# A change to a kernel

A Trainium2 kernel in Tile. Each change is traced through the code before it is run; then its result is given, and at the end why.

## The inputs

From the reference program:

~~~python
D_MODEL = 2048
BATCH = 1
SEQ = 256
DEPTH = 2
D_FOURIER = D_MODEL // 2
FOURIER_GROUPS = 8
FOURIER_GROUP_DIM = D_FOURIER // FOURIER_GROUPS
V_HEAD_DIM = 128
D_ATTN = D_MODEL // 2
N_HEADS = D_ATTN // V_HEAD_DIM
QK_NOPE_DIM = 128
QK_ROPE_DIM = 64
QK_HEAD_DIM = QK_NOPE_DIM + QK_ROPE_DIM
Q_LORA_RANK = D_MODEL // 4
KV_LORA_RANK = D_MODEL // 8
D_MIX = D_FOURIER + D_ATTN
IN_SPLITS = (D_FOURIER, D_FOURIER, Q_LORA_RANK, KV_LORA_RANK, QK_ROPE_DIM, D_ATTN)
D_IN = sum(IN_SPLITS)
ROPE_THETA = 10000.0
Q_BLOCK = 128
NORM_EPS = 1e-6
DEEPNORM_ALPHA = (2 * DEPTH) ** 0.25
DEEPNORM_BETA = (8 * DEPTH) ** -0.25
DEPTH_2 = 1
N_META = 16
POOL_WIDTH = D_MODEL // 2
POOL_WINDOWS = (2, 4, 8, 16)
N_POOL_GROUPS = len(POOL_WINDOWS)
POOL_GROUP_DIM = POOL_WIDTH // N_POOL_GROUPS
CONV_WIDTH = D_MODEL // 2
CONV_KERNEL = 31
D_FF = 4 * D_MODEL
IN_COLS = POOL_WIDTH + 2 * CONV_WIDTH + 2 * D_MODEL
RMS_EPS = 1e-6
LN_EPS = 1e-5
_drawn_inputs = setup_inputs
def setup_inputs(seed=0):
    out = dict(first_inputs(seed))
    for name, value in second_inputs(seed + 1).items():
        if name != "x":
            out[name + "_2"] = value
    return out
def setup_inputs(seed=0):
    import zlib
    import numpy as np
    out = dict(_drawn_inputs(seed))
    spreads = {}
    factors = {'b_ada': 6.314,
     'q_norm': 8.0,
     'w_q_b': 3.469,
     'kv_norm': 8.0,
     'b_dw_2': 3.34,
     'conv_ln_b_2': 6.497}
    for name, (base, spread) in spreads.items():
        noise = np.random.default_rng([zlib.crc32(name.encode()), seed]).standard_normal(out[name].shape)
        drawn = base * np.exp(spread * noise) if base else spread * noise
        out[name] = __import__('jax').numpy.asarray(drawn.astype(out[name].dtype))
    for name, factor in factors.items():
        out[name] = (out[name] * factor).astype(out[name].dtype)
    return out
~~~

## The kernel

This version passes the check below. Parts that the changes do not touch are left out, as marked.

~~~python
import math
from collections import deque
from contextlib import ExitStack
import numpy as np
import concourse.bass as bass
import concourse.tile as tile
from concourse import mybir
from concourse._compat import with_exitstack
F32 = mybir.dt.float32
F32R = mybir.dt.float32r
I32 = mybir.dt.int32
AF = mybir.ActivationFunctionType
ALU = mybir.AluOpType
AX = mybir.AxisListType
PSUM = bass.MemoryType.PSUM
D = 2048
T = 256
KT = D // 128
H = 8
NM = 16
TM = T + NM
QK_SCALE = 1.0 / math.sqrt(192)
ALPHA = 4.0 ** 0.25
TWO_PI = 2.0 * math.pi
LAG = 2
RAW_BUFS = 5
TAIL = 4
V_QN, V_KVN, V_PS, V_BDW, V_CG, V_CB, V_GMIX, V_GMLP = 0, 8, 12, 20, 28, 36, 44, 60
V_ROWS = 76
C_ID, C_ROT, C_DUP, C_DUPS, C_FREQ, C_SGN = 0, 128, 256, 384, 512, 513
C_COLS = 514
class Stream:
    def __init__(self, nc, raw_pool, hl_pool):
        self.nc, self.raw_pool, self.hl_pool = nc, raw_pool, hl_pool
        self.dmas, self.pieces = [], []
        self.n_dma = self.n_split = 0
        self.raw, self.ready = {}, deque()
    def push(self, src, shape, pieces):
        self.dmas.append((src, shape))
        for p in pieces:
            self.pieces.append((len(self.dmas) - 1, p))
    def dma_to(self, n):
        while self.n_dma < min(n, len(self.dmas)):
            src, shape = self.dmas[self.n_dma]
            size = int(np.prod(shape))
            raw = self.raw_pool.tile([128, 2048], F32, name="raw", tag="raw")[:, :size]
# ... lines 47 to 56 left out
            self.n_dma += 1
    def split(self):
        i, fn = self.pieces[self.n_split]
        self.dma_to(i + RAW_BUFS)
        got = fn(self.raw[i])
        if got is not None:
            self.ready.append(got)
        self.n_split += 1
    def advance(self, n=LAG):
        while len(self.ready) < n and self.n_split < len(self.pieces):
            self.split()
    def take(self, ahead=True):
        self.advance(1)
        got = self.ready.popleft()
        if ahead:
            self.advance()
        return got
@with_exitstack
def body(ctx: ExitStack, tc: tile.TileContext, a: dict):
    nc = tc.nc
    out = a["out"]
    pool = lambda name, bufs, **kw: ctx.enter_context(tc.tile_pool(name=name, bufs=bufs, **kw))
    const = pool("const", 1)
    raw_p = pool("raw", RAW_BUFS)
    hl_p = pool("hl", LAG + 1)
    x_p = pool("x", 1)
    t2_p = pool("t2", 38)
    t1_p = pool("t1", 7)
    b8_p = pool("b8", 4)
    sm_p = pool("sm", 4)
    psm = pool("psm", 6, space=PSUM)
    pss = pool("pss", 2, space=PSUM)
    act, dve, pe, gps = nc.scalar, nc.vector, nc.tensor, nc.gpsimd
    def t2(dt=F32R, name="t2"):
        return t2_p.tile([128, 2, TM], dt, name=name, tag="t2")
    def t1():
        return t1_p.tile([128, TM], F32, name="t1", tag="t1")
    def b8():
        return b8_p.tile([128, 8 * (TM + 14)], F32, name="b8", tag="b8")
    def sm(w=1, dt=F32):
        return sm_p.tile([128, 4], dt, name="sm", tag="sm", bufs=20)[:, :w]
    def bank(side=False):
        if side:
            return pss.tile([128, 512], F32, name="bs", tag="bs")
        return psm.tile([128, 512], F32, name="bm", tag="bm")
    def flat(t):
        return t.rearrange("p a t -> p (a t)")
    def tt(o, i0, i1, op, eng=None):
        (eng or dve).tensor_tensor(out=o, in0=i0, in1=i1, op=op)
    def stt(o, i0, s, i1, op0, op1, eng=None):
        (eng or dve).scalar_tensor_tensor(out=o, in0=i0, scalar=s, in1=i1, op0=op0, op1=op1)
    def ts(o, i0, s1, op0, s2=None, op1=None, eng=None):
        if op1 is None:
            (eng or dve).tensor_scalar(out=o, in0=i0, scalar1=s1, scalar2=None, op0=op0)
        else:
            (eng or dve).tensor_scalar(out=o, in0=i0, scalar1=s1, scalar2=s2, op0=op0, op1=op1)
    def split(hi, lo, src):
        act.copy(out=hi, in_=src)
        tt(lo, src, hi.bitcast(F32), ALU.subtract)
    def mm(o, l, r, start, stop):
        pe.matmul(o, l, r, start=start, stop=stop)
    def mm3(o, lh, ll, rh, rl, start, stop):
        mm(o, lh, rh, start, False)
        mm(o, lh, rl, False, False)
        mm(o, ll, rh, False, stop)
    def rsqrt(o, v, np_=128):
        w = v.shape[-1]
        new = (lambda dt=F32: sm(w, dt)) if w <= 4 else (lambda dt=F32: t1_p.tile([128, TM], dt, name="t1", tag="t1")[:, :w])
# ... lines 125 to 139 left out
    S = Stream(nc, raw_p, hl_p)
    def hl(n, wide=False):
        if wide:
            return flat(t2(name="hi"))[:, :n], flat(t2(name="lo"))[:, :n]
        return (
            hl_p.tile([128, 768], F32R, name="hi", tag="hi")[:, :n],
            hl_p.tile([128, 768], F32R, name="lo", tag="lo")[:, :n],
        )
    def piece(k, c=slice(None), wide=False):
        def fn(raw):
            src = raw[:, k, c]
            h, l = hl(src.shape[-1], wide)
            split(h, l, src)
            return h, l
        return fn
    def plain(w, k0, nk, c0, n):
        src = w[k0 * 128:(k0 + nk) * 128, c0:c0 + n].rearrange("(k p) n -> p k n", p=128)
        S.push(src, [nk, n], [piece(k) for k in range(nk)])
    def blocks(w, k0, k1, c0, n):
        nk = min(4, 2048 // n, k1 - k0)
        return [lambda k=k: plain(w, k, nk, c0, n) for k in range(k0, k1, nk)]
    def blocks_B(w, k0, tail=0):
        got = []
        for hf in range(2):
            for k in range(0, KT, 2):
                src = w[(k0 + k) * 128:(k0 + k + 2) * 128, hf * 1024:(hf + 1) * 1024].rearrange("(k p) n -> p k n", p=128)
                pcs = [piece(kk, slice(nb * 512, nb * 512 + 512), hf == 1 and k + kk >= KT - tail)
                       for kk in range(2) for nb in range(2)]
                got.append(lambda src=src, pcs=pcs: S.push(src, [2, 1024], pcs))
        return got
    def wq_piece(k):
        def fn(raw):
            h, l = hl(768)
            for o, s0, w in ((0, 0, 128), (512, 128, 64)):
                src = raw[:, k].rearrange("p (h e) -> p h e", h=4)[:, :, s0:s0 + w]
                hv = h[:, o:o + 4 * w].rearrange("p (h e) -> p h e", h=4)
                lv = l[:, o:o + 4 * w].rearrange("p (h e) -> p h e", h=4)
                split(hv, lv, src)
            return h, l
        return fn
    def proj_blocks(l, hf):
        got = []
        for k in (0, 2):
            src = a["w_q_b"][l][k * 128:(k + 2) * 128, hf * 768:(hf + 1) * 768].rearrange("(k p) n -> p k n", p=128)
            got.append(lambda src=src: S.push(src, [2, 768], [wq_piece(0), wq_piece(1)]))
        for q in (0, 1):
            src = a["w_kv_b"][l][:, hf * 1024 + q * 512:hf * 1024 + (q + 1) * 512].rearrange("(k p) n -> p k n", p=128)
            got.append(lambda src=src: S.push(src, [2, 512], [piece(0), piece(1)]))
        return got
    W_IN_GROUPS = [
# ... lines 190 to 197 left out
    def group_cols(g):
        c, tiles = [], 0
        for key in g[1]:
            m = 64 if key[0] == "kr" else 128
            c.append((tiles, m, key))
            tiles += m
        return c, tiles
    cst = const.tile([128, C_COLS], F32, name="cst")
    ident = cst[:, C_ID:C_ID + 128]
    ones = const.tile([128, 128], F32, name="ones")
    vcol = const.tile([128, V_ROWS], F32, name="vcol")
    cact = const.tile([128, KT], F32, name="cact")
    hcg = const.tile([128, 16], F32, name="hcg")
    dft = const.tile([128, 2, 256], F32R, name="dft")
    cosT = const.tile([128, T], F32, name="cosT")
    sinT = const.tile([128, T], F32, name="sinT")
    modc = [const.tile([128, 2, KT], F32, name=f"modc{l}") for l in range(2)]
    x = [x_p.tile([128, D], F32, name=f"x{t}") for t in range(2)]
    def vc(base, i):
        return vcol[:, base + i:base + i + 1]
    def fin_pair(b, m):
        def fin(o):
            t = t1()
            act.copy(out=t[:m, :T], in_=b[:m, T:2 * T])
            tt(o, b[:m, :T], t[:m, :T], ALU.add)
        return fin
    def gemm_T(tiles, kts, mov, consume, mode="pair", before=None, pump=None):
        banks = {}
        for ki, k in enumerate(kts):
# ... lines 227 to 244 left out
            if pump is not None:
                pump()
    def gemm_B(kts, st, consume, before=None, pump=None, tail=0, after_half=None):
        for hf in range(2):
            banks = {}
            def go(ki, nb, h, l, toks):
                xs = st(kts[ki])
                first, last = ki == 0, ki == len(kts) - 1
                for tk in toks:
                    if first:
                        banks[tk, nb] = bank()
                    s = slice(tk * 128, tk * 128 + 128)
                    mm3(banks[tk, nb], xs[:, 0, s], xs[:, 1, s], h, l, first, last)
                    if last:
                        consume(hf, tk, nb, banks[tk, nb])
# ... lines 260 to 278 left out
        def __init__(self):
            self.q = deque()
        def add(self, g):
            self.q.append(g)
        def pump(self, n=1):
            while self.q and n:
                try:
                    next(self.q[0])
                    n -= 1
                except StopIteration:
                    self.q.popleft()
        def drain(self):
            while self.q:
                self.pump()
    side = Side()
    def ln_stats(tk, st, p):
        dve.bn_stats(out=st[:, p], in_=x[tk][:, p * 512:(p + 1) * 512])
    def ln_finish(st, eps):
        mv = sm(2)
        dve.bn_aggr(out=mv, in_=st)
        v = sm()
        ts(v, mv[:, 1:2], eps, ALU.add)
        r = sm()
        rsqrt(r, v)
        return mv[:, 0:1], r
    def norm_x(tk):
        st = stats_tile()
        for p in range(4):
            ln_stats(tk, st, p)
        mu, r = ln_finish(st, 1e-6)
        for p in range(4):
            t = flat(t2(F32, name="xh"))[:, :512]
            ts(t, x[tk][:, p * 512:(p + 1) * 512], mu, ALU.subtract, r, ALU.mult)
            pieces[tk, p] = t
    def stats_tile():
        return sm_p.tile([128, 4, 6], F32, name="st", tag="st", bufs=3)
    pieces = {}
    def transposes(j):
        b = bank(side=True)
        for kk in range(2):
            kt = 2 * j + kk
            for tk in range(2):
                src = pieces[tk, kt // 4][:, (kt % 4) * 128:(kt % 4 + 1) * 128]
                o = kk * 256 + tk * 128
                pe.transpose(b[:, o:o + 128], src, ident)
        return b
    def ada_reduce_cols(acc, n, dst):
        b = bank(side=True)
        for i in range(n):
            mm(b[:, i:i + 1], acc[:, i * 128:(i + 1) * 128], ones[:, 0:1], True, True)
        dve.tensor_copy(dst, b[:, :n])
    def ada_reduce_rows(acc, dst):
        for i in range(4):
            b = bank(side=True)
            mm(b, ones, acc[:, i * 512:(i + 1) * 512], True, True)
            act.copy(out=dst[:, i * 512:(i + 1) * 512], in_=b)
    def acc_tile(l, part):
        acc = b8()[:, :D]
        gps.memset(acc, 0.0)
        gps.dma_start(out=acc[0:1, :], in_=a["b_ada"][l:l + 1, part * D:(part + 1) * D])
        return acc
    ADA0_DVE = 320
    ADA_DVE = 1152
    def ada_add(acc, raw, kt, on_pool):
        w = cact[:, kt:kt + 1]
        if on_pool:
            act.activation(out=raw, in_=raw, func=AF.Identity, scale=w)
            tt(acc, acc, raw, ALU.add, eng=gps)
        else:
            stt(acc, raw, w, acc, ALU.mult, ALU.add)
    class AdaPart:
        def __init__(self, l, part, done):
            self.l, self.part, self.done, self.acc = l, part, done, None
        def blocks(self):
            got = []
            for kt in range(KT):
                src = a["w_ada"][self.l][kt * 128:(kt + 1) * 128, self.part * D:(self.part + 1) * D]
                def fn(raw, kt=kt):
                    if kt == 0:
                        ada_finish()
                        self.acc = acc_tile(self.l, self.part)
                    for c, on_pool in ((slice(0, ADA_DVE), False), (slice(ADA_DVE, D), True)):
                        ada_add(self.acc[:, c], raw[:, c], kt, on_pool)
                    if kt == KT - 1:
                        finished.append(self)
                got.append(lambda src=src, fn=fn: S.push(src, [D], [fn]))
            return got
    finished = deque()
    def ada_finish():
        while finished:
            p = finished.popleft()
            p.done(p.acc)
    gate = {}
    def gate_done(l):
        def fn(acc):
            gate[l] = b8()[:, :D]
            ada_reduce_rows(acc, gate[l])
        return fn
    def mod_done(l, part):
        def fn(acc):
            ada_reduce_cols(acc, KT, modc[l][:, part, :])
            if part == 1:
                ts(modc[l][:, 1, :], modc[l][:, 1, :], 1.0, ALU.add)
        return fn
    cs, fold_pending = {}, deque()
    def cs_piece(raw):
        for st in range(2):
            for tab in range(2):
                t = t2(name="cs")
                split(t[:, 0, :T], t[:, 1, :T], raw[:, st, tab])
                cs[st, tab] = t
    def fmix_piece(g0):
        def fn(raw):
            h, l = flat(t2(name="fh"))[:, :512], flat(t2(name="fl"))[:, :512]
            split(h, l, raw)
            fold_pending.append((g0, h, l))
        return fn
    def fourier_blocks(l, g0):
        got = []
        if g0 == 0:
            src = a["dfts"].rearrange("(s p) t n -> p s t n", p=128)
            got.append(lambda: S.push(src, [2, 2, T], [cs_piece]))
        wsrc = a["w_fmix"][l][g0:g0 + 4].rearrange("g c d -> c g d")
        got.append(lambda: S.push(wsrc, [4, 128], [lambda raw: fmix_piece(g0)(raw.rearrange("p g d -> p (g d)"))]))
        return got
    def layer(l, after_x):
        zz = {}
# ... lines 406 to 408 left out
        AB = {}
        u2 = {}
        kr = {}
        def ztile(i):
            if i // 2 not in zp:
                zp[i // 2] = t2(F32, name="zz")
            return zp[i // 2][:, i % 2, :T]
        def mk_z(i, full):
            th = t1()
            act.activation(out=th[:, :T], in_=full, func=AF.Tanh, scale=0.5)
            o = ztile(i)
            stt(o, th[:, :T], 1.0, full, ALU.add, ALU.mult)
            zz[i] = o
        def mk_u(g, full):
            t = t2(name="u2")
            split(t[:, 0, :T], t[:, 1, :T], full)
            u2[g] = t
        def mk_kr(full):
            b = bank(side=True)
            mm(b[:, :T], cst[:64, C_DUP:C_DUP + 128], full, True, True)
            b2 = bank(side=True)
            mm(b2[:, :T], cst[:64, C_DUPS:C_DUPS + 128], full, True, True)
            m1 = t1()
            m2 = t1()
            tt(m1[:, :T], b[:, :T], cosT, ALU.mult)
            tt(m2[:, :T], b2[:, :T], sinT, ALU.mult)
            r = t1()
            tt(r[:, :T], m1[:, :T], m2[:, :T], ALU.add)
            for e in range(2):
                t = t2(name="kr")
                gps.memset(t[:, :, :T].bitcast(F32), 0.0)
                s = slice(64 * e, 64 * e + 64)
                split(t[s, 0, :T], t[s, 1, :T], r[s, :T])
                kr[e] = t
        cf = {}
        def ctile(i):
            if i // 2 not in cf:
                cf[i // 2] = t2(F32, name="cf")
            return cf[i // 2][:, i % 2, :T]
        def rms_gen():
# ... lines 449 to 451 left out
            for i in range(6):
                sq[i] = t1()
                act.activation(out=sq[i][:, :T], in_=ctile(i), func=AF.Square)
            for ci, (i0, n) in enumerate(nt.values()):
                for tk in range(2):
# ... lines 457 to 466 left out
            for ci in range(2):
                for tk in range(2):
                    d = t1()
                    ts(d[:, :128], ones, r[:, 2 * ci + tk:2 * ci + tk + 1], ALU.mult)
                    o = ci * 256 + tk * 128
                    mm(b[:, o:o + 128], d[:, :128], ident, True, True)
            yield
            for i in range(6):
# ... lines 475 to 478 left out
                c2[i] = t2(name="c2")
                split(c2[i][:, 0, :T], c2[i][:, 1, :T], t[:, :T])
                if i % 2:
                    yield
        def fold(g0, h, lo):
            for gp in range(2):
                b = bank(side=True)
                for tab in range(2):
                    s = slice(gp * 256, gp * 256 + 256)
                    c = slice(tab * 128, tab * 128 + 128)
                    mm3(b[:, tab * 256:(tab + 1) * 256], dft[:, 0, c], dft[:, 1, c], h[:, s], lo[:, s], True, True)
                v = b.rearrange("p (t g d) -> p t g d", t=2, g=2)
                for g in range(2):
                    t = t2(name="AB")
                    split(
                        t[:, 0, :T].rearrange("p (t d) -> p t d", t=2),
                        t[:, 1, :T].rearrange("p (t d) -> p t d", t=2),
                        v[:, :, g, :],
                    )
                    AB[g0 + 2 * gp + g] = t
        PQ = {}
        def four_a(g):
            b = bank(side=True)
            u = u2[g]
            ab = AB[g]
            for st in range(2):
                s = slice(st * 128, st * 128 + 128)
                mm3(b[:, st * 256:st * 256 + 256], u[:, 0, s], u[:, 1, s], ab[:, 0, :T], ab[:, 1, :T], True, True)
            for st in range(2):
                t = t2(name="PQ")
                split(t[:, 0, :T], t[:, 1, :T], b[:, st * 256:st * 256 + 256])
                PQ[g, st] = t
        def four_b(g):
            b = bank(side=True)
            n = 0
            for st in range(2):
                for tab in range(2):
                    c = slice(tab * 128, tab * 128 + 128)
                    p = PQ[g, st]
                    mm3(b[:, :T], p[:, 0, c], p[:, 1, c], cs[st, tab][:, 0, :T], cs[st, tab][:, 1, :T], n == 0, n == 3)
                    n += 1
            t = t1()
            tt(t[:, :T], b[:, :T], zz[g], ALU.mult)
            yT[g] = t2(name="yT")
            split(yT[g][:, 0, :T], yT[g][:, 1, :T], t[:, :T])
        def four_gen(g0):
            yield
            fold(*fold_pending.popleft())
            yield
            for i in range(5):
                if i < 4:
                    four_a(g0 + i)
                    yield
                if i >= 1:
                    four_b(g0 + i - 1)
                    yield
        qT, qrT, kT, vt = {}, {}, {}, {}
        def mk_q(key, b, m):
            kind, i = key
            t = t2(name="q2")
            if kind == "qn":
                split(t[:, 0, :T], t[:, 1, :T], b[:, :T])
                qT[i] = t
            else:
                f = t1()
                act.copy(out=f[:, :T], in_=b[:, :T])
                bb = bank(side=True)
                mm(bb[:, :T], cst[:, C_ROT:C_ROT + 128], f[:, :T], True, True)
                m1, m2, r = t1(), t1(), t1()
                tt(m1[:, :T], f[:, :T], cosT, ALU.mult)
                tt(m2[:, :T], bb[:, :T], sinT, ALU.mult)
                tt(r[:, :T], m1[:, :T], m2[:, :T], ALU.add)
                split(t[:, 0, :T], t[:, 1, :T], r[:, :T])
                qrT[i] = t
        def project(hf, pump=None):
            tiles = [(512 + 128 * j, 128, ("qr", 2 * hf + j)) for j in range(2)]
            tiles += [(128 * i, 128, ("qn", 4 * hf + i)) for i in range(4)]
            gemm_T(tiles, range(4), lambda k: c2[k], mk_q, mode="one", pump=pump)
            for q in range(2):
                h0 = 4 * hf + 2 * q
                bk = [bank() for _ in range(2)]
                bv = bank()
                for k in range(2):
                    hh, ll = S.take()
                    xm = c2[4 + k]
                    for i in range(2):
                        wh, wl = hh[:, i * 256:i * 256 + 128], ll[:, i * 256:i * 256 + 128]
                        mm3(bk[i][:, :T], wh, wl, xm[:, 0, :T], xm[:, 1, :T], k == 0, k == 1)
                    if k == 0:
                        h_0, l_0 = hh, ll
                for tk in range(2):
                    s = slice(tk * 128, tk * 128 + 128)
                    for k in range(2):
                        wh, wl = (h_0, l_0) if k == 0 else (hh, ll)
                        wh = wh.rearrange("p (h e) -> p h e", h=2)[:, :, 128:256]
                        wl = wl.rearrange("p (h e) -> p h e", h=2)[:, :, 128:256]
                        xm = c2[4 + k]
                        o = bv[:, tk * 256:(tk + 1) * 256].rearrange("p (h e) -> p h e", h=2)
                        mm3(o, xm[:, 0, s], xm[:, 1, s], wh, wl, k == 0, k == 1)
                for i in range(2):
                    t = t2(name="k2")
                    split(t[:, 0, :T], t[:, 1, :T], bk[i][:, :T])
                    kT[h0 + i] = t
                for tk in range(2):
                    t = t2(name="v2")
                    split(t[:, 0, :T], t[:, 1, :T], bv[:, tk * 256:(tk + 1) * 256])
                    vt[h0 // 2, tk] = t
                if pump is not None:
                    pump()
        P, PT = {}, {}
        def att_a(h):
            b = bank(side=True)
            q, k, qr, krr = qT[h], kT[h], qrT[h // 2], kr[h % 2]
            for qt in range(2):
                s = slice(qt * 128, qt * 128 + 128)
                o = b[:, qt * 256:qt * 256 + 256]
                mm3(o, q[:, 0, s], q[:, 1, s], k[:, 0, :T], k[:, 1, :T], True, False)
                mm3(o, qr[:, 0, s], qr[:, 1, s], krr[:, 0, :T], krr[:, 1, :T], False, True)
            mx = sm(2)
            dve.tensor_reduce(out=mx, in_=b.rearrange("p (a t) -> p a t", a=2), axis=AX.X, op=ALU.max)
            nm = sm(2)
# ... lines 600 to 602 left out
            for qt in range(2):
                act.activation(out=p[:, qt, :T], in_=b[:, qt * 256:qt * 256 + 256], func=AF.Exp,
                               scale=QK_SCALE, bias=nm[:, qt:qt + 1], accum_out=sums[:, qt:qt + 1])
            ri = sm(2)
# ... lines 607 to 610 left out
        def att_b(h):
            b = bank(side=True)
            p = P.pop(h)
            for kt in range(2):
                for qt in range(2):
                    o = kt * 256 + qt * 128
                    pe.transpose(b[:, o:o + 128], p[:, qt, kt * 128:(kt + 1) * 128], ident)
            for kt in range(2):
                t = t2(name="pT")
                split(t[:, 0, :T], t[:, 1, :T], b[:, kt * 256:kt * 256 + 256])
                PT[h, kt] = t
        def att_c(h):
            b = bank(side=True)
            e = slice((h % 2) * 128, (h % 2) * 128 + 128)
            for kt in range(2):
                v, p = vt[h // 2, kt], PT.pop((h, kt))
                mm3(b[:, :T], v[:, 0, e], v[:, 1, e], p[:, 0, :T], p[:, 1, :T], kt == 0, kt == 1)
            t = t1()
            tt(t[:, :T], b[:, :T], zz[8 + h], ALU.mult)
            yT[8 + h] = t2(name="yT")
            split(yT[8 + h][:, 0, :T], yT[8 + h][:, 1, :T], t[:, :T])
        def att_gen(h0):
            for i in range(6):
                if i >= 2:
                    att_c(h0 + i - 2)
                    yield
                if 1 <= i < 5:
                    att_b(h0 + i - 1)
                    yield
                if i < 4:
                    att_a(h0 + i)
                    yield
        def consume(key, full):
            kind, i = key
            if kind == "z":
                mk_z(i, full)
            elif kind == "u":
                mk_u(i, full)
            elif kind == "kr":
                mk_kr(full)
        hT = {}
        def modulate(kt, src):
            f = t1()
            ts(f[:, :T], src, modc[l][:, 1, kt:kt + 1], ALU.mult, modc[l][:, 0, kt:kt + 1], ALU.add)
            hT[kt] = t2(name="hT")
            split(hT[kt][:, 0, :T], hT[kt][:, 1, :T], f[:, :T])
        def group_events(gi, pump):
            if gi == 0:
                side.add(rms_gen())
            if gi == 3:
                side.add(four_gen(0))
            if gi == 4:
                side.add(four_gen(4))
        def pump():
            ada_finish()
            side.pump()
# ... lines 667 to 701 left out
                def cons(key, b, m):
                    o = acc_view(key)
                    if blk == 0:
                        act.copy(out=o, in_=b[:m, :T])
                    else:
                        tt(o, b[:m, :T], o, ALU.add)
                    if blk == 3:
                        consume(key, o)
# ... lines 710 to 715 left out
            def before(k):
                if k % 2 == 0:
                    for j in ((0, 1, 2) if k == 0 else (k // 2 + 2,)):
                        if j < 8:
                            b = transposes(j)
                            for kk in range(2):
                                modulate(2 * j + kk, b[:, kk * 256:kk * 256 + 256])
            def cons(key, b, m):
                kind, i = key
                if kind in ("cq", "ckv"):
                    o = ctile(i + (4 if kind == "ckv" else 0))
                    act.copy(out=o, in_=b[:m, :T])
                elif kind == "kr":
                    f = t1()
                    act.copy(out=f[:m, :T], in_=b[:m, :T])
                    consume(key, f[:m, :T])
                else:
                    consume(key, b[:m, :T])
# ... lines 734 to 738 left out
        while 5 not in c2:
# ... lines 740 to 746 left out
        def need(k):
            while k not in yT:
                side.pump(1)
                assert side.q or k in yT
        sts = [stats_tile() for _ in range(2)]
        gb = []
        def load_gb(hf):
            if hf == 0:
                for name in ("ln_g", "ln_b"):
                    t = b8()[:, :D]
                    gps.dma_start(out=t, in_=a[name][l:l + 1, :].to_broadcast([128, D]))
                    gb.append(t)
# ... lines 759 to 777 left out
    def rms_x(tk, ss):
        s = sm()
        dve.tensor_reduce(out=s, in_=ss, axis=AX.X, op=ALU.add)
        v = sm()
        ts(v, s, 1.0 / D, ALU.mult, 1e-6, ALU.add)
        r = sm()
        rsqrt(r, v)
        return r
    def sq_sum(src, o):
        t = flat(t2(F32, name="sq"))[:, :512]
        act.activation(out=t, in_=src, func=AF.Square, accum_out=o)
    def rms_pieces(tk):
        ss = sm(4)
        for p in range(4):
            sq_sum(x[tk][:, p * 512:(p + 1) * 512], ss[:, p:p + 1])
        r = rms_x(tk, ss)
        for p in range(4):
            t = flat(t2(F32, name="xh"))[:, :512]
            ts(t, x[tk][:, p * 512:(p + 1) * 512], r, ALU.mult)
            pieces[tk, p] = t
# ... lines 798 to 820 left out
    OUT_GROUPS = [(0, 6), (6, 6), (12, 4)]
    def block2():
        hT, before = scaled_input(V_GMIX, True)
        zt, dT, vt, th, yp, cT = {}, {}, {}, {}, {}, {}
        gpost = b8()[:, :D]
        gps.dma_start(out=gpost, in_=a["g_post_mix"][0:1, :].to_broadcast([128, D]))
# ... lines 827 to 845 left out
        POOL_CT = (1, 4, 6)
# ... lines 847 to 926 left out
        def pump():
            side.pump()
            conv.pump()
# ... lines 930 to 952 left out
        def half(b):
            t = t1()
            act.activation(out=t[:, :T], in_=b[:, T:], func=AF.Copy, scale=0.5)
            y = t1()
            stt(y[:, :T], b[:, :T], 0.5, t[:, :T], ALU.mult, ALU.add)
            return y[:, :T]
        mT = {}
        def cons_a(n, b, m):
            y = half(b)
            stt(th[n][:, 0, :T], th[n][:, 0, :T], 1.0, y, ALU.add, ALU.mult)
        def cons_b(n, b, m):
            y = half(b)
            mb = t1()
            stt(mb[:, :T], th[n][:, 1, :T], 1.0, y, ALU.add, ALU.mult)
            s = t1()
            tt(s[:, :T], mb[:, :T], th[n][:, 0, :T], ALU.add)
            mT[n] = t2(name="mT")
            split(mT[n][:, 0, :T], mT[n][:, 1, :T], s[:, :T])
            th.pop(n)
# ... lines 972 to 981 left out
        def cons_o(hf, tk, nb, b):
            p = hf * 2 + nb
            c = slice(p * 512, (p + 1) * 512)
            sq_sum(b, ss[tk][:, p:p + 1])
            tt(og[tk][:, c], b, gpost[:, c], ALU.mult)
            if p == 3:
                r = rms_x(tk, ss[tk])
                for p in range(4):
                    c = slice(p * 512, (p + 1) * 512)
                    stt(x[tk][:, c], og[tk][:, c], r, x[tk][:, c], ALU.mult, ALU.add)
                rms_pieces(tk)
        gemm_B(list(range(16)), lambda k: mT[k], cons_o, tail=TAIL)
    def mlp():
        hT, before = scaled_input(V_GMLP, False)
        gpost = b8()[:, :D]
        gps.dma_start(out=gpost, in_=a["g_post_mlp"][0:1, :].to_broadcast([128, D]))
# ... lines 998 to 1001 left out
            def cons_up(n, b, m):
                f = t1()
                fin_pair(b, m)(f[:, :T])
                r = t1()
                stt(r[:, :T], f[:, :T], 0.0, f[:, :T], ALU.max, ALU.mult)
                rT[n] = t2(name="rT")
                split(rT[n][:, 0, :T], rT[n][:, 1, :T], r[:, :T])
# ... lines 1009 to 1031 left out
    ada0 = {}
    def ada_block0(blk):
        holder = {}
        def get():
            if not holder:
                t = b8()[:, :1024].rearrange("p (a n) -> p a n", a=2)
                gps.memset(t, 0.0)
                for part in range(2):
                    c = part * D + blk * 512
                    gps.dma_start(out=t[0:1, part, :], in_=a["b_ada"][0:1, c:c + 512])
                holder[0] = t
            return holder[0]
        ada0[blk] = get
        wv = a["w_ada"][0].rearrange("k (s n) -> k s n", s=3)
        got = []
        for k in range(0, KT, 2):
            def fn(raw, k=k):
                acc = get()
                for kk in range(2):
                    for c, on_pool in ((slice(0, ADA0_DVE), False), (slice(ADA0_DVE, 512), True)):
                        ada_add(acc[:, :, c], raw[:, kk, :, c], k + kk, on_pool)
            src = [wv[kk * 128:(kk + 1) * 128, 0:2, blk * 512:(blk + 1) * 512] for kk in (k, k + 1)]
            got.append(lambda src=src, fn=fn: S.push(src, [2, 2, 512], [fn]))
        return got
    def merge(main, extra, per):
        for i, m in enumerate(main):
            m()
            for e in extra[i * per:(i + 1) * per]:
                e()
        for e in extra[len(main) * per:]:
            e()
    def plan():
        gate0 = AdaPart(0, 2, gate_done(0)).blocks()
        ada = [ada_block0(blk) for blk in range(4)]
        for b in ada[0]:
            b()
        for blk in range(4):
            main = []
            for gi, g in enumerate(W_IN_GROUPS):
                if blk == 3 and gi in (3, 4):
                    main += fourier_blocks(0, 4 * (gi - 3))
                main += blocks(a["w_in"][0], 4 * blk, 4 * blk + 4, g[0], group_cols(g)[1])
            if blk == 3:
                merge(main, gate0[:9], 1)
            else:
                merge(main, ada[blk + 1], 1)
        for l in range(2):
            main = []
            extra = []
            if l == 1:
                for gi, g in enumerate(W_IN_GROUPS):
                    if gi in (3, 4):
                        main += fourier_blocks(1, 4 * (gi - 3))
                    main += blocks(a["w_in"][1], 0, KT, g[0], group_cols(g)[1])
                extra = AdaPart(1, 2, gate_done(1)).blocks()
            main += proj_blocks(l, 0) + proj_blocks(l, 1)
            main += blocks_B(a["w_out"][l], 0, TAIL)
            if l == 0:
                extra = gate0[9:]
                for part in range(2):
                    extra += AdaPart(1, part, mod_done(1, part)).blocks()
            merge(main, extra, 2 if l == 0 else 1)
        main = []
        for gi, g in enumerate(W2_GROUPS):
            main += blocks(a["w_in_2"][0], 0, KT, g[0], group_cols(g)[1])
        for gp in range(2):
            src = a["w_pool_grp"][0][2 * gp:2 * gp + 2].rearrange("g (k p) n -> p (g k) n", p=128)
            def fn(i):
                def f(raw):
                    r = raw[:, 2 * i:2 * i + 2].rearrange("p k n -> p (k n)")
                    h, l = hl(512)
                    split(h, l, r)
                    return h, l
                return f
            main.append(lambda src=src: S.push(src, [4, 256], [fn(0), fn(1)]))
        for w in ("w_pool_out", "w_conv_out"):
            for i0, n in OUT_GROUPS:
                main += blocks(a[w][0], 0, 8, i0 * 128, n * 128)
        main += blocks_B(a["w_o"][0], 0, TAIL)
        for j in range(4):
            for i0, n in OUT_GROUPS:
                main += blocks(a["w_up"][0], 0, KT, j * D + i0 * 128, n * 128)
            main += blocks_B(a["w_down"][0], 16 * j, TAIL if j == 3 else 0)
        for m in main:
            m()
    def setup_early():
# ... lines 1118 to 1120 left out
        for tk in range(2):
# ... lines 1122 to 1133 left out
        th = t1()[:, :KT]
        act.activation(out=th, in_=ct, func=AF.Tanh, scale=0.5)
        stt(cact, th, 1.0, ct, ALU.add, ALU.mult)
        ts(cact, cact, 0.5, ALU.mult)
        return vrow
    def setup_late(vrow):
        b = bank(side=True)
        pe.transpose(b[:, :V_ROWS], vrow, ident[:V_ROWS, :V_ROWS])
        dve.tensor_copy(vcol, b[:, :V_ROWS])
        ts(hcg, vcol[:, V_CG:V_CG + 16], 0.5, ALU.mult)
        draw = t1()[:, :256]
        nc.scalar.dma_start(out=draw, in_=a["dftc"])
        split(dft[:, 0], dft[:, 1], draw)
        pi = t1_p.tile([128, T], I32, name="pi", tag="t1")
        nc.scalar.dma_start(out=pi, in_=a["positions"].to_broadcast([128, T]))
        ang, k, q = t1()[:, :T], t1()[:, :T], t1()[:, :T]
# ... lines 1150 to 1186 left out
        for kt in range(KT):
# ... lines 1188 to 1202 left out
_IN = ["x", "c", "positions", "w_ada", "b_ada", "w_in", "q_norm", "w_q_b", "kv_norm", "w_kv_b", "w_fmix", "w_out",
# ... lines 1204 to 1211 left out
    dftc = np.concatenate([np.cos(ang), np.sin(ang)], 1) / np.sqrt(128)
# ... lines 1213 to 1223 left out
def kernel(**inputs):
# ... lines 1225 to 1231 left out
    for name, v in given.items():
        v = np.ascontiguousarray(v)
        arrays[f"in_{name}_dram"] = v
        args[name] = nc.dram_tensor(f"in_{name}_dram", v.shape, mybir.dt.from_np(v.dtype), kind="ExternalInput").ap()
    args["out"] = nc.dram_tensor("out_0_dram", (1, T, D), F32, kind="ExternalOutput").ap()
# ... lines 1237 to 1241 left out
~~~

## The check

Each version is built for the chip and then run in the instruction-level simulator with its race detector on. The run must end, and the outputs must be finite and agree with the reference within bounds. A version can fail by a data race, a semaphore race, a deadlock, NaN or inf, wrong values, a read of memory that it has not written, or a refusal by the build. The simulator fills memory that was never written with NaN and refuses most reads of bytes that still belong to an earlier tile. Tile gives a tile its slot at its first write; tiles of one tag take their slots in the order in which the code first writes them, while other ready work may be reordered; a deadlock over slots is found when the kernel is built.

## Change 1, to the kernel above

~~~diff
--- before.py
+++ after.py
@@ -25,6 +25,9 @@
 LAG = 2
 RAW_BUFS = 5
 TAIL = 4
+WHOLE = (False, False)
+GATE0 = 9
+ADA_MERGE = (0, 2, 1)
 V_QN, V_KVN, V_PS, V_BDW, V_CG, V_CB, V_GMIX, V_GMLP = 0, 8, 12, 20, 28, 36, 44, 60
 V_ROWS = 76
 C_ID, C_ROT, C_DUP, C_DUPS, C_FREQ, C_SGN = 0, 128, 256, 384, 512, 513
@@ -80,7 +83,7 @@
     raw_p = pool("raw", RAW_BUFS)
     hl_p = pool("hl", LAG + 1)
     x_p = pool("x", 1)
-    t2_p = pool("t2", 38)
+    t2_p = pool("t2", 39)
     t1_p = pool("t1", 7)
     b8_p = pool("b8", 4)
     sm_p = pool("sm", 4)
@@ -208,7 +211,6 @@
     vcol = const.tile([128, V_ROWS], F32, name="vcol")
     cact = const.tile([128, KT], F32, name="cact")
     hcg = const.tile([128, 16], F32, name="hcg")
-    dft = const.tile([128, 2, 256], F32R, name="dft")
     cosT = const.tile([128, T], F32, name="cosT")
     sinT = const.tile([128, T], F32, name="sinT")
     modc = [const.tile([128, 2, KT], F32, name=f"modc{l}") for l in range(2)]
@@ -380,26 +382,42 @@
             if part == 1:
                 ts(modc[l][:, 1, :], modc[l][:, 1, :], 1.0, ALU.add)
         return fn
+    def operand(l, name):
+        return t2(F32 if WHOLE[l] else F32R, name=name)
+    def store(l, t, src, width=T, rows=slice(None), view=lambda v: v):
+        if WHOLE[l]:
+            act.copy(out=view(t[rows, 0, :width]), in_=src)
+        else:
+            split(view(t[rows, 0, :width]), view(t[rows, 1, :width]), src)
+    def prod(l, o, x, xc, y, yc, start, stop):
+        if WHOLE[l]:
+            mm(o, x[:, 0, xc], y[:, 0, yc], start, stop)
+        else:
+            mm3(o, x[:, 0, xc], x[:, 1, xc], y[:, 0, yc], y[:, 1, yc], start, stop)
     cs, fold_pending = {}, deque()
-    def cs_piece(raw):
-        for st in range(2):
-            for tab in range(2):
-                t = t2(name="cs")
-                split(t[:, 0, :T], t[:, 1, :T], raw[:, st, tab])
-                cs[st, tab] = t
-    def fmix_piece(g0):
-        def fn(raw):
-            h, l = flat(t2(name="fh"))[:, :512], flat(t2(name="fl"))[:, :512]
-            split(h, l, raw)
-            fold_pending.append((g0, h, l))
-        return fn
     def fourier_blocks(l, g0):
         got = []
+        def cs_piece(raw):
+            for st in range(2):
+                for tab in range(2):
+                    cs[st, tab] = operand(l, "cs")
+                    store(l, cs[st, tab], raw[:, st, tab])
+        def dft_piece(raw):
+            cs["dft"] = operand(l, "dft")
+            store(l, cs["dft"], raw)
+        def fmix_piece(raw):
+            ops = []
+            for gp in range(2):
+                t = operand(l, "fm")
+                store(l, t, raw[:, 2 * gp:2 * gp + 2].rearrange("p g d -> p (g d)"))
+                ops.append(t)
+            fold_pending.append((g0, ops))
         if g0 == 0:
             src = a["dfts"].rearrange("(s p) t n -> p s t n", p=128)
             got.append(lambda: S.push(src, [2, 2, T], [cs_piece]))
+            got.append(lambda: S.push(a["dftc"], [256], [dft_piece]))
         wsrc = a["w_fmix"][l][g0:g0 + 4].rearrange("g c d -> c g d")
-        got.append(lambda: S.push(wsrc, [4, 128], [lambda raw: fmix_piece(g0)(raw.rearrange("p g d -> p (g d)"))]))
+        got.append(lambda: S.push(wsrc, [4, 128], [fmix_piece]))
         return got
     def layer(l, after_x):
         zz = {}
@@ -420,9 +438,8 @@
             stt(o, th[:, :T], 1.0, full, ALU.add, ALU.mult)
             zz[i] = o
         def mk_u(g, full):
-            t = t2(name="u2")
-            split(t[:, 0, :T], t[:, 1, :T], full)
-            u2[g] = t
+            u2[g] = operand(l, "u2")
+            store(l, u2[g], full)
         def mk_kr(full):
             b = bank(side=True)
             mm(b[:, :T], cst[:64, C_DUP:C_DUP + 128], full, True, True)
@@ -435,11 +452,11 @@
             r = t1()
             tt(r[:, :T], m1[:, :T], m2[:, :T], ALU.add)
             for e in range(2):
-                t = t2(name="kr")
-                gps.memset(t[:, :, :T].bitcast(F32), 0.0)
+                kr[e] = operand(l, "kr")
+                z = kr[e][:, :, :T]
+                gps.memset(z if WHOLE[l] else z.bitcast(F32), 0.0)
                 s = slice(64 * e, 64 * e + 64)
-                split(t[s, 0, :T], t[s, 1, :T], r[s, :T])
-                kr[e] = t
+                store(l, kr[e], r[s, :T], rows=s)
         cf = {}
         def ctile(i):
             if i // 2 not in cf:
@@ -480,42 +497,33 @@
                 split(c2[i][:, 0, :T], c2[i][:, 1, :T], t[:, :T])
                 if i % 2:
                     yield
-        def fold(g0, h, lo):
+        def fold(g0, ops):
             for gp in range(2):
                 b = bank(side=True)
                 for tab in range(2):
-                    s = slice(gp * 256, gp * 256 + 256)
                     c = slice(tab * 128, tab * 128 + 128)
-                    mm3(b[:, tab * 256:(tab + 1) * 256], dft[:, 0, c], dft[:, 1, c], h[:, s], lo[:, s], True, True)
+                    prod(l, b[:, tab * 256:(tab + 1) * 256], cs["dft"], c, ops[gp], slice(0, T), True, True)
                 v = b.rearrange("p (t g d) -> p t g d", t=2, g=2)
                 for g in range(2):
-                    t = t2(name="AB")
-                    split(
-                        t[:, 0, :T].rearrange("p (t d) -> p t d", t=2),
-                        t[:, 1, :T].rearrange("p (t d) -> p t d", t=2),
-                        v[:, :, g, :],
-                    )
-                    AB[g0 + 2 * gp + g] = t
+                    t = AB[g0 + 2 * gp + g] = operand(l, "AB")
+                    store(l, t, v[:, :, g, :], view=lambda w: w.rearrange("p (t d) -> p t d", t=2))
         PQ = {}
+        full_t = slice(0, T)
         def four_a(g):
             b = bank(side=True)
-            u = u2[g]
-            ab = AB[g]
             for st in range(2):
                 s = slice(st * 128, st * 128 + 128)
-                mm3(b[:, st * 256:st * 256 + 256], u[:, 0, s], u[:, 1, s], ab[:, 0, :T], ab[:, 1, :T], True, True)
+                prod(l, b[:, st * 256:st * 256 + 256], u2[g], s, AB[g], full_t, True, True)
             for st in range(2):
-                t = t2(name="PQ")
-                split(t[:, 0, :T], t[:, 1, :T], b[:, st * 256:st * 256 + 256])
-                PQ[g, st] = t
+                PQ[g, st] = operand(l, "PQ")
+                store(l, PQ[g, st], b[:, st * 256:st * 256 + 256])
         def four_b(g):
             b = bank(side=True)
             n = 0
             for st in range(2):
                 for tab in range(2):
                     c = slice(tab * 128, tab * 128 + 128)
-                    p = PQ[g, st]
-                    mm3(b[:, :T], p[:, 0, c], p[:, 1, c], cs[st, tab][:, 0, :T], cs[st, tab][:, 1, :T], n == 0, n == 3)
+                    prod(l, b[:, :T], PQ[g, st], c, cs[st, tab], full_t, n == 0, n == 3)
                     n += 1
             t = t1()
             tt(t[:, :T], b[:, :T], zz[g], ALU.mult)
@@ -535,9 +543,9 @@
         qT, qrT, kT, vt = {}, {}, {}, {}
         def mk_q(key, b, m):
             kind, i = key
-            t = t2(name="q2")
+            t = operand(l, "q2")
             if kind == "qn":
-                split(t[:, 0, :T], t[:, 1, :T], b[:, :T])
+                store(l, t, b[:, :T])
                 qT[i] = t
             else:
                 f = t1()
@@ -548,7 +556,7 @@
                 tt(m1[:, :T], f[:, :T], cosT, ALU.mult)
                 tt(m2[:, :T], bb[:, :T], sinT, ALU.mult)
                 tt(r[:, :T], m1[:, :T], m2[:, :T], ALU.add)
-                split(t[:, 0, :T], t[:, 1, :T], r[:, :T])
+                store(l, t, r[:, :T])
                 qrT[i] = t
         def project(hf, pump=None):
             tiles = [(512 + 128 * j, 128, ("qr", 2 * hf + j)) for j in range(2)]
@@ -576,13 +584,11 @@
                         o = bv[:, tk * 256:(tk + 1) * 256].rearrange("p (h e) -> p h e", h=2)
                         mm3(o, xm[:, 0, s], xm[:, 1, s], wh, wl, k == 0, k == 1)
                 for i in range(2):
-                    t = t2(name="k2")
-                    split(t[:, 0, :T], t[:, 1, :T], bk[i][:, :T])
-                    kT[h0 + i] = t
+                    kT[h0 + i] = operand(l, "k2")
+                    store(l, kT[h0 + i], bk[i][:, :T])
                 for tk in range(2):
-                    t = t2(name="v2")
-                    split(t[:, 0, :T], t[:, 1, :T], bv[:, tk * 256:(tk + 1) * 256])
-                    vt[h0 // 2, tk] = t
+                    vt[h0 // 2, tk] = operand(l, "v2")
+                    store(l, vt[h0 // 2, tk], bv[:, tk * 256:(tk + 1) * 256])
                 if pump is not None:
                     pump()
         P, PT = {}, {}
@@ -592,8 +598,8 @@
             for qt in range(2):
                 s = slice(qt * 128, qt * 128 + 128)
                 o = b[:, qt * 256:qt * 256 + 256]
-                mm3(o, q[:, 0, s], q[:, 1, s], k[:, 0, :T], k[:, 1, :T], True, False)
-                mm3(o, qr[:, 0, s], qr[:, 1, s], krr[:, 0, :T], krr[:, 1, :T], False, True)
+                prod(l, o, q, s, k, full_t, True, False)
+                prod(l, o, qr, s, krr, full_t, False, True)
             mx = sm(2)
             dve.tensor_reduce(out=mx, in_=b.rearrange("p (a t) -> p a t", a=2), axis=AX.X, op=ALU.max)
             nm = sm(2)
@@ -616,15 +622,14 @@
                     o = kt * 256 + qt * 128
                     pe.transpose(b[:, o:o + 128], p[:, qt, kt * 128:(kt + 1) * 128], ident)
             for kt in range(2):
-                t = t2(name="pT")
-                split(t[:, 0, :T], t[:, 1, :T], b[:, kt * 256:kt * 256 + 256])
-                PT[h, kt] = t
+                PT[h, kt] = operand(l, "pT")
+                store(l, PT[h, kt], b[:, kt * 256:kt * 256 + 256])
         def att_c(h):
             b = bank(side=True)
             e = slice((h % 2) * 128, (h % 2) * 128 + 128)
             for kt in range(2):
                 v, p = vt[h // 2, kt], PT.pop((h, kt))
-                mm3(b[:, :T], v[:, 0, e], v[:, 1, e], p[:, 0, :T], p[:, 1, :T], kt == 0, kt == 1)
+                prod(l, b[:, :T], v, e, p, full_t, kt == 0, kt == 1)
             t = t1()
             tt(t[:, :T], b[:, :T], zz[8 + h], ALU.mult)
             yT[8 + h] = t2(name="yT")
@@ -1053,13 +1058,18 @@
             src = [wv[kk * 128:(kk + 1) * 128, 0:2, blk * 512:(blk + 1) * 512] for kk in (k, k + 1)]
             got.append(lambda src=src, fn=fn: S.push(src, [2, 2, 512], [fn]))
         return got
-    def merge(main, extra, per):
+    def merge(main, extra, lead, per, every):
+        extra = deque(extra)
+        def go(n):
+            while extra and n:
+                extra.popleft()()
+                n -= 1
+        go(lead)
         for i, m in enumerate(main):
             m()
-            for e in extra[i * per:(i + 1) * per]:
-                e()
-        for e in extra[len(main) * per:]:
-            e()
+            if i % every == every - 1:
+                go(per)
+        go(-1)
     def plan():
         gate0 = AdaPart(0, 2, gate_done(0)).blocks()
         ada = [ada_block0(blk) for blk in range(4)]
@@ -1072,9 +1082,9 @@
                     main += fourier_blocks(0, 4 * (gi - 3))
                 main += blocks(a["w_in"][0], 4 * blk, 4 * blk + 4, g[0], group_cols(g)[1])
             if blk == 3:
-                merge(main, gate0[:9], 1)
+                merge(main, gate0[:GATE0], 0, 1, 1)
             else:
-                merge(main, ada[blk + 1], 1)
+                merge(main, ada[blk + 1], 0, 1, 1)
         for l in range(2):
             main = []
             extra = []
@@ -1087,10 +1097,13 @@
             main += proj_blocks(l, 0) + proj_blocks(l, 1)
             main += blocks_B(a["w_out"][l], 0, TAIL)
             if l == 0:
-                extra = gate0[9:]
+                extra = gate0[GATE0:]
                 for part in range(2):
                     extra += AdaPart(1, part, mod_done(1, part)).blocks()
-            merge(main, extra, 2 if l == 0 else 1)
+            if l == 0:
+                merge(main, extra, *ADA_MERGE)
+            else:
+                merge(main, extra, 0, 1, 1)
         main = []
         for gi, g in enumerate(W2_GROUPS):
             main += blocks(a["w_in_2"][0], 0, KT, g[0], group_cols(g)[1])
@@ -1141,9 +1154,6 @@
         pe.transpose(b[:, :V_ROWS], vrow, ident[:V_ROWS, :V_ROWS])
         dve.tensor_copy(vcol, b[:, :V_ROWS])
         ts(hcg, vcol[:, V_CG:V_CG + 16], 0.5, ALU.mult)
-        draw = t1()[:, :256]
-        nc.scalar.dma_start(out=draw, in_=a["dftc"])
-        split(dft[:, 0], dft[:, 1], draw)
         pi = t1_p.tile([128, T], I32, name="pi", tag="t1")
         nc.scalar.dma_start(out=pi, in_=a["positions"].to_broadcast([128, T]))
         ang, k, q = t1()[:, :T], t1()[:, :T], t1()[:, :T]
~~~

### Trace

1. Hunks in the diff's order.
- Constants: `WHOLE = (False, False)`, `GATE0 = 9`, `ADA_MERGE = (0, 2, 1)`.
- `t2_p`: 38 slots become 39.
- `const`: the tile `dft` [128, 2, 256] F32R is dropped.
- New helpers `operand`, `store`, `prod`. `cs_piece` and `fmix_piece` move into `fourier_blocks`. New `dft_piece`, with a stream block `S.push(a["dftc"], [256], [dft_piece])`.
- `mk_u`, `mk_kr`, `fold`, `four_a`, `mk_q`, `project`, `att_b`: splits into operand tiles go through `store` (tag `t2`); `fold`, `four_a`, `four_b`, `att_a`, `att_c`: `mm3` calls go through `prod` (side banks).
- `merge` takes `lead, per, every`; its three calls in `plan` change.
- `setup_late`: the `draw` t1 tile, its DMA and its split go.

2. Helpers. Both entries of `WHOLE` are False, so `operand` gives `t2(F32R)`, `store` reaches `split(view(t[rows, 0, :width]), view(t[rows, 1, :width]), src)`, and `prod` reaches `mm3(o, x[:, 0, xc], x[:, 1, xc], y[:, 0, yc], y[:, 1, yc], start, stop)`. The whole-precision branches, in which an F32 matmul would be mixed in, are never emitted. The parameter `x` of `prod` shadows the residual list only inside `prod`, whose body needs no residual.

3. Does `l` mean the layer wherever the helpers are called? In `layer(l, after_x)` the nested functions shown do not bind `l` (`project` uses `ll` and `l_0`). In `fourier_blocks(l, g0)` it is the parameter, fixed per call, so no late binding to a loop of `plan`. `full_t` is assigned in `layer` before any generator can run `att_a`. The names resolve.

4. Space, since the total is near the limit; bytes per partition, with each slot rounded up to 32.
- raw 5·8192 = 40960; hl 2·3·3072 = 18432; x 16384.
- t2 39·2176 = 84864; t1 7·1088 = 7616; b8 4·9152 = 36608.
- const without `dft`: 2080 + 512 + 320 + 64 + 64 + 1024 + 1024 + 256 = 5344.
- sm 20·32 + 3·96 = 928.
- Sum 211136, against about 208 KiB = 212992 as the Trainium skill gives on its SBUF page.

The previous sum was 211008: one slot adds 2176 and `dft` returns 2048. The printed allocations leave about 1,700 bytes; tags in left-out lines are not visible.

5. Who writes the DFT table before `fold` reads it? The pushes for g0 = 0 are in the order cs, dft, fmix. `split()` runs pieces in that order and `dft_piece` sets `cs["dft"]` before `fmix_piece` appends to `fold_pending`. `fold` runs only after `fold_pending.popleft()`, so `cs["dft"]` exists and its hi and lo halves were written by the ACT copy and the DVE subtract. Tile orders the matmuls behind both. A second set for layer 1 is made when layer 1's stream is reached, behind the whole of layer 0's projections and `w_out` blocks, while read-ahead stops at two ready pieces. Layer 0's `fold` is traced before that, so it binds the old tile.

6. Shapes at the new stream block. `raw_pool.tile(...)[:, :size]` with size 256 gives [128, 256]. Lines 47 to 56, which form the view and issue the DMA, are left out; a one-entry shape is already carried by AdaPart's `S.push(src, [D], [fn])`. The removed lines copied `a["dftc"]` straight into an F32 [128, 256] tile, so the source has that layout and type. `store(l, cs["dft"], raw)` writes columns 0 to 255 of both halves. `fold` reads 0:128 and 128:256 of each half; columns 256 to 271 are untouched and unread.

7. Fmix values. `raw` is [128, 4, 128]. For gp = 0, groups 0 and 1 flatten to 256 columns in `ops[0]`; for gp = 1, groups 2 and 3 go to `ops[1]`. The old code flattened all four and took columns `gp * 256` onward, which are the same numbers. The output `b[:, tab * 256:(tab + 1) * 256]` has 256 fp32, so both tabs fill exactly one bank of 512. `store` with `view` rearranges 256 columns to [2, 128], matching `v[:, :, g, :]`.

8. Accumulation flags. In `prod`, `mm3` passes `start` to the first matmul and `stop` to the last. `att_a` has (True, False), then (False, True), over the same columns, as before. `four_b` keeps `n == 0, n == 3`: trips 0, 1, 2, 3 give start, none, none, stop. In `four_a` the st = 0 group ends before st = 1 starts in the same bank, so a bit clear by the second group meets only a finished sum; the PSUM page says data is not cleared, only bits. `fold`'s tab loop has the same shape.

9. `mk_kr`: could the unwritten half of the partitions be read? `memset(z.bitcast(F32), 0.0)` covers 128 partitions, both halves, columns 0 to 255. Then rows 0:64 (e = 0) or 64:128 (e = 1) are overwritten from `r[s, :T]`, with input and output on the same start partition. `att_a` reads columns 0:256 only.

10. t2 slots: does the table kept in the pool deadlock it? Slots come from a free pool and are released after the last accessor. In the old code the fmix pair took two tiles; the new pair also takes two, and `ops[0]` frees no later than before. All other operands are first written in the same sequence. `dft` adds one live tile from `dft_piece` to the second `fold` of the layer, that is +1 demand in a window, against 39 instead of 38 slots everywhere. In code order, a first write that had a free slot under 38 still has one under 39.

11. Raw slots: `dma_to(i + 5)` at piece i's block issues at most through block i + 4, which can take the slot of block i − 1 or any other freed one; the pieces of block i − 1 were already traced. The extra block takes one turn in that pool and returns None, so `advance` simply goes on to the next piece. No circular wait arises.

12. `merge`. With (0, 2, 1): `go(0)` does nothing; `i % 1 == 0` equals `every - 1` = 0, so two extras follow each main; this is the old per = 2. With (0, 1, 1) one follows each. `go(-1)` counts down through −2, −3, always truthy, until `extra` is empty. `gate0[:9]` and `gate0[9:]` still partition the 16 blocks.

13. The dft block lengthens `main` by one in block 3 and in layer 1, so extras behind it may move by one block relative to the weights. The first gate extra follows main 0, before it, so the `acc_tile` b8 request keeps its place. A later kt moves at most one block; `pump` still calls `ada_finish`. Could this upset the four b8 slots? Gate accumulator and `gate[l]` are created in the same order, and the `ln_g`/`ln_b` loads come after them. How many weight blocks precede depends on `W_IN_GROUPS`, left out, so exact positions cannot be formed; no printed line turns on them.

14. Removed setup lines: `draw` used one t1 slot with its own DMA and split; semaphores belong to Tile, so no explicit wait is orphaned. Every printed reader of `dft` is inside `fold`, which now reads `cs["dft"]`. Subsequent t1 tiles just find one more slot.

15. Weighing: with both flags False the arithmetic is the old arithmetic, and the merge schedule differs only by one stream block. The riskiest new access is `fold`'s read of `cs["dft"]` from a recycled t2 slot; it closes by the push order in `fourier_blocks` and by `t2_p = pool("t2", 39)`. Residual risk lies in the left-out `dma_to` view and the narrow SBUF margin. The forecast is a pass.

Verdict before the run: it passes the check (chance of passing: 90 in 100).

### Result

The version passed the check.

## Why change 1 passed

A near version deadlocked:

~~~text
DeadlockException: Deadlock detected!
Tile AB_7141 (needed by I-7142, InstTensorCopy from kernel.py::117) is waiting for a slot of tag 't2' of pool 't2' (bufs=38); all of that tag's slots are held by AB_7138, c2_6210, c2_6215, c2_6236, c2_6241, c2_6262, c2_6267, cs_6721, cs_6724, cs_6727, cs_6730, dft_6735, fm_7043, fm_7046, hT_5532, hT_5537, hT_5547, hT_5552, hT_5562, hT_5567, hT_5637, hT_5642, hT_5703, hT_5708, hT_5769, hT_5774, hT_5835, hT_5840, hT_5901, hT_5906, u2_7074, u2_7080, u2_7086, u2_7092, zz_6444, zz_6457, zz_6786, zz_6799.
[cut]
~~~

From that version to this one:

~~~diff
--- before.py
+++ after.py
@@ -84,5 +84,5 @@
     hl_p = pool("hl", LAG + 1)
     x_p = pool("x", 1)
-    t2_p = pool("t2", 38)
+    t2_p = pool("t2", 39)
     t1_p = pool("t1", 7)
     b8_p = pool("b8", 4)
~~~

The easiest break was the `t2` pool. The old `dft` sat in `const`; the change makes it a pool tile by `cs["dft"] = operand(l, "dft")`. It is written before the fmix pieces and stays live until the second `fold` of a layer, so a window that already filled the pool needs one slot more. `t2_p = pool("t2", 39)` supplies it.

The near version keeps 38 and stops at the build. AB_7141 waits while all 38 slots are held: sixteen hT, six c2, four each of cs, u2 and zz, two fm, one AB_7138 and dft_6735. The AB tiles are the ones `fold` makes. Only the pool size differs between the two versions, so the thirty-ninth slot is what prevents this deadlock. The parent managed with 38 because its table held no `t2` slot.

The deciding rule comes from the message: a tile not yet written whose tag has no free slot cannot get its first write until a held slot is released, and if none can be, the build deadlocks. The extra slot costs 2176 bytes against the 2048 that the dropped `dft` returns, for a printed total of 211136 against roughly 212992.

On a chip. No chip run of this version is shown, and a pass in the simulator leaves that open.

The trace in hindsight. The forecast was right. Step 10 decided it: one more live tile from `dft_piece` to the second `fold`, against one more slot, 39 instead of 38. The near version shows that the added slot is required and not spare. The sums of step 4 recount to 211136 and, for the parent, 211008. The pass settles the open doubts about the raw view that step 6 could not see, about the shifted extras of step 13, and about the tight SBUF margin. Steps 6 and 13 rested partly on left-out lines: `dma_to` and `W_IN_GROUPS`.

To carry over. When a table moves from a constant tile into a shared slot pool, count its lifetime against that tag's peak, check that the pool grew by as many slots, and check that the bytes still fit.
